# A decoder block: SSD mixer, windowed-average mixer, gates and MLP

A Trainium2 kernel in Tile, and a series of changes to it. Each change is traced through the code, then its result is given.

The kernel runs one layer over 512 tokens plus 16 leading ones: eight SSD groups, a windowed-average mixer over four channel pairs, sigmoid gates, an output projection and a feed-forward part. Weights arrive in host-packed blocks in the order in which the code takes them, and ACT and DVE split nearly all of them, or sums formed from them, into high and low F32R parts so that three PE products stand for one fp32 product. The group loop weaves `ssd(g, cur)` with generators that project the next group, form the output product or prepare differences of `u`. The averaging phase takes pair `POOL_ORDER[0]` through `pool_tile` and the other three through `pool_pair`, a seven-product block scheme whose results `averaged` turns into window means less the tile itself. Tile derives the semaphores from tile accesses, slots of a tag are handed out in the order of first writes, and `tc.issue_after` adds order edges on one engine.

## The inputs

The reference program's inputs, by name, type and shape:

~~~text
x: float32 [1, 512, 1024]
meta_tokens: float32 [16, 1024]
mix_norm_w: float32 [1, 1024]
w_in: float32 [1, 1024, 9248]
b_gate: float32 [1, 2048]
pool_w_group: float32 [1, 4, 256, 256]
pool_scale: float32 [1, 1024]
w_pool_up: float32 [1, 1024, 1024]
conv_w: float32 [1, 4, 4096]
conv_b: float32 [1, 4096]
dt_bias: float32 [1, 32]
a_log: float32 [1, 32]
d_skip: float32 [1, 32]
ssd_norm_w: float32 [1, 2048]
w_ssd_out: float32 [1, 2048, 1024]
w_o: float32 [1, 1024, 1024]
mlp_norm_w: float32 [1, 1024]
w_ff1: float32 [1, 1024, 4096]
w_ff2: float32 [1, 4096, 1024]
final_norm_w: float32 [1024]
~~~

## The kernel

This version passes the check below. Parts that the changes do not touch are left out, as marked.

~~~python
from contextlib import ExitStack, nullcontext
import numpy as np
import concourse.bass as bass
from concourse import mybir
from concourse._compat import with_exitstack
from concourse.masks import make_identity
F32 = mybir.dt.float32
F32R = mybir.dt.float32r
AF = mybir.ActivationFunctionType
ALU = mybir.AluOpType
P = 128
D = 1024
SEQ = 512
NM = 16
L = SEQ + NM
HALF = L // 2
NK = D // P
G = 8
R = 4
HEADS = 32
DI = 2048
FF = 4096
EPS = 1e-5
WIN = (2, 4, 8, 16)
OFF_Z = 1024
OFF_XBC = 3072
OFF_DT = 7168
OFF_GATE = 7200
V_MIX, V_BG, V_PS, V_CW, V_CB, V_DS, V_SN, V_MN, V_DTB, V_AL = (
    0, 8, 24, 32, 160, 192, 208, 224, 232, 233)
V_N = 234
GATES_FIRST = 4
GATE_AT = {1: 4, 2: 5, 3: 6}
POOL_ORDER = (3, 2, 1, 0)
MERGE = (0, 4, 1, 5, 2, 6, 3, 7)
WO_ORDER = [(q, i) for q in ("b11", "b12", "b22") for i in range(2)]
WARM = 9
SKIP = 8
TN = (L - SKIP) // 2
SUMS_AT = (1, 2, 3, 5)
@with_exitstack
def kernel_body(ctx: ExitStack, tc, xT, x, w, vec, fnw, out):
    nc = tc.nc
    act, dve, pe, pool = nc.scalar, nc.vector, nc.tensor, nc.gpsimd
    const = ctx.enter_context(tc.tile_pool(name="const", bufs=1, side="left"))
    wp = ctx.enter_context(tc.tile_pool(name="wp", bufs=4, side="left"))
    dram = ctx.enter_context(tc.tile_pool(name="dram", bufs=1, space=bass.MemoryType.DRAM))
    psa = ctx.enter_context(tc.tile_pool(name="psa", bufs=2, space=bass.MemoryType.PSUM))
    psb = ctx.enter_context(tc.tile_pool(name="psb", bufs=4, space=bass.MemoryType.PSUM))
    nblk = [0]
    def block_tiles():
        b = nblk[0]
        nblk[0] += 1
        return (b, wp.tile([P, 1024], F32, tag="raw", name=f"raw{b}", bufs=3),
                wp.tile([P, 1024], F32R, tag="whi", name=f"whi{b}"),
                wp.tile([P, 1024], F32R, tag="wlo", name=f"wlo{b}"))
    def block_load(t, c):
        nc.sync.dma_start(t[1][:, c], w[t[0], :, c])
    def block_part(t, c):
        block_load(t, c)
        block_split(t, c)
    def block_split(t, c):
        b, raw, hi, lo = t
        act.copy(hi[:, c], raw[:, c])
        dve.tensor_tensor(lo[:, c], raw[:, c], hi[:, c].bitcast(F32), op=ALU.subtract)
    def block():
        t = block_tiles()
        block_part(t, slice(0, 1024))
        return t[2:]
    def raw_block():
        b = nblk[0]
        nblk[0] += 1
        t = wp.tile([P, 1024], F32, tag="raw", name=f"raw{b}", bufs=3)
        nc.sync.dma_start(t, w[b])
        return t
    def split_form(src, c, name):
        hi = wp.tile([P, 1024], F32R, tag="whi", name=f"whi{name}")
        lo = wp.tile([P, 1024], F32R, tag="wlo", name=f"wlo{name}")
        act.copy(hi[:, c], src[:, c])
        dve.tensor_tensor(lo[:, c], src[:, c], hi[:, c].bitcast(F32), op=ALU.subtract)
        return hi, lo
    def units():
        while True:
            hi, lo = block()
            for j in range(NK):
                yield hi[:, j * P : (j + 1) * P], lo[:, j * P : (j + 1) * P]
    def mm3s(ps, pairs, first=True, last=True):
        for n, ((ah, al), (bh, bl)) in enumerate(pairs):
            pe.matmul(ps, ah, bh, start=first and n == 0, stop=False)
            pe.matmul(ps, ah, bl, start=False, stop=False)
        for n, ((ah, al), (bh, bl)) in enumerate(pairs):
            pe.matmul(ps, al, bh, start=False, stop=last and n == len(pairs) - 1)
    ident = const.tile([P, P], F32, name="ident")
    make_identity(nc, ident)
    ones_r = const.tile([P, P], F32R, name="ones_r")
    ones_f = const.tile([P, P], F32, name="ones_f")
    dve.memset(ones_f, 1.0)
    dve.tensor_copy(ones_r, ones_f)
    tri = const.tile([P, P], F32, name="tri")
    pool.affine_select(out=tri, in_=ones_f, compare_op=ALU.is_ge, fill=0.0, base=0,
                       pattern=[[1, P]], channel_multiplier=-1)
    sel = const.tile([P, 2, P], F32, name="sel")
    dve.tensor_copy(sel[:, 0, :], ident[:, P - 1 : P].to_broadcast([P, P]))
    dve.tensor_copy(sel[:, 1, :], ident[:, NM - 1 : NM].to_broadcast([P, P]))
    eps = const.tile([P, 1], F32, name="eps")
    dve.memset(eps, EPS)
    vs = const.tile([P, V_N], F32, name="vs")
    nc.scalar.dma_start(vs, vec)
    def col(off, i, n=P):
        return vs[:n, off + i : off + i + 1]
    dtok = const.tile([P, 2, 4, HEADS], F32, name="dtok")
    dtm = const.tile([NM, 2, HEADS], F32, name="dtm")
    dec = const.tile([P, 4, HEADS], F32, name="dec")
    cdec = const.tile([P, 4, HEADS], F32, name="cdec")
    decm = const.tile([NM, HEADS], F32, name="decm")
    u_stack = ExitStack()
    up = u_stack.enter_context(tc.tile_pool(name="up", bufs=1, side="left"))
    uh = [up.tile([P, 64 + SEQ], F32R, name=f"uh{k}")[:, 64 - NM :] for k in range(NK)]
    ul = [up.tile([P, 64 + SEQ], F32R, name=f"ul{k}")[:, 64 - NM :] for k in range(NK)]
    gc_stack = ExitStack()
    gc = gc_stack.enter_context(tc.tile_pool(name="gc", bufs=2, side="left", reuse_waits="tile"))
    m1p = ctx.enter_context(tc.tile_pool(name="m1p", bufs=1, side="right", reuse_waits="tile"))
    m1 = [m1p.tile([P, SEQ], F32, tag=f"m1_{d}", name=f"m1_{d}") for d in range(NK)]
    def psum2(name):
        return psa.tile([P, 1024], F32, tag="mm", name=name)
    def psum1(name):
        return psb.tile([P, 512], F32, tag="s", name=name)
    def proj_step(outs, k, wblk, rhs):
        wh, wl = (t[:, k * P : (k + 1) * P] for t in wblk)
        for o, c in outs:
            pe.matmul(o, wh, rhs[0][k][:, c], start=k == 0, stop=False)
            pe.matmul(o, wh, rhs[1][k][:, c], start=False, stop=False)
        for o, c in outs:
            pe.matmul(o, wl, rhs[0][k][:, c], start=False, stop=k == NK - 1)
    def proj(outs, wblk, rhs):
        for part in range(2):
            for k in range(NK):
                wt = wblk[part][:, k * P : (k + 1) * P]
                for o, c in outs:
                    pe.matmul(o, wt, rhs[0][k][:, c], start=part == 0 and k == 0, stop=part == 1 and k == NK - 1)
                    if part == 0:
                        pe.matmul(o, wt, rhs[1][k][:, c], start=False, stop=False)
    def wide(ps, skip=0):
        h = (L - skip) // 2
        runs = [(ps[:, 512 - h : 512], slice(skip, skip + h)),
                (ps[:, 512 : 512 + h], slice(skip + h, L))]
        return runs, ps[:, 512 - h : 512 + h]
    def narrow(ps):
        return [(ps, slice(NM, L))]
    pre_stack = ExitStack()
    pre = pre_stack.enter_context(tc.tile_pool(name="pre", bufs=1, side="right"))
    xt = [pre.tile([P, L], F32, name=f"xt{k}") for k in range(NK)]
    xh = [pre.tile([P, 64 + SEQ], F32R, name=f"xh{k}")[:, 64 - NM :] for k in range(NK)]
    xl = [pre.tile([P, 64 + SEQ], F32R, name=f"xl{k}")[:, 64 - NM :] for k in range(NK)]
    pre.tile([P, 24], F32, name="x_pad")
    rsb = pre.tile([P, L], F32, name="rsb")
    q = pre.tile([P, L], F32, name="q")
    X, U = (xh, xl), (uh, ul)
    H = HEADS
    HF = (slice(0, HALF), slice(HALF, L))
# ... lines 161 to 165 left out
    wdt = pre.tile([P, NK, H], F32, name="wdt")
    wB, wC = block_tiles(), block_tiles()
    e32 = pre.tile([P, 2 * H], F32, name="e32")[:, :H]
# ... lines 169 to 174 left out
    def x_load(k):
        nc.sync.dma_start(xt[k], xT[:, k, :])
    def x_split(k):
        act.activation(xh[k], xt[k], AF.Copy, scale=col(V_MIX, k))
        dve.scalar_tensor_tensor(xl[k], xt[k], col(V_MIX, k), xh[k].bitcast(F32),
                                 op0=ALU.mult, op1=ALU.subtract)
    def dt_step(kb):
        for i, run in enumerate(HF):
            for c in range(4):
                k = kb + c
                pe.matmul(pdt[i][c * H : (c + 1) * H, :HALF], wdt[:, k, :], xt[k][:, run],
                          start=kb == 0, stop=kb == 4, skip_group_check=True)
    def bc_step(k):
        proj_step(runsB, k, wB[2:], X)
        proj_step(runsC, k, wC[2:], X)
# ... lines 190 to 200 left out
    def square(k):
        if k == 0:
            act.activation(q, xt[k], AF.Square)
        else:
            s = pre.tile([P, L], F32, tag="sq", name=f"sq{k}", bufs=2)
            act.activation(s, xt[k], AF.Square)
            dve.tensor_tensor(q, q, s, op=ALU.add)
# ... lines 208 to 221 left out
    dts_ = pre.tile([P, L], F32, name="dtp")
# ... lines 223 to 230 left out
    def col_sums(name, qt, n2, tags, bufs=1):
        qh = n2.tile(list(qt.shape), F32R, tag=tags[0], name=f"qh{name}", bufs=bufs)
        ql = n2.tile(list(qt.shape), F32R, tag=tags[1], name=f"ql{name}", bufs=bufs)
        act.copy(qh, qt)
        dve.tensor_tensor(ql, qt, qh.bitcast(F32), op=ALU.subtract)
        return qh, ql
    NT = L // 6
# ... lines 238 to 240 left out
    rs = pre.tile([NT, 6], F32, name="rs")
    rsh = pre.tile([NT, 6], F32R, name="rsh")
    rsl = pre.tile([NT, 6], F32R, name="rsl")
# ... lines 244 to 248 left out
    for t, name in ((rsh, "dgh"), (rsl, "dgl")):
        d = pre.tile([NT, 6, NT], F32R, tag="sq", name=name, bufs=2)
# ... lines 251 to 261 left out
    dp = dts.enter_context(tc.tile_pool(name="dp", bufs=1, side="right"))
    W = P + NM
    def dtile(name):
        return dp.tile([P, W], F32, name=name)
# ... lines 266 to 272 left out
    ea = dp.tile([P, 1], F32, name="ea")
# ... lines 274 to 288 left out
    acs_d = dram.tile([H, SEQ], F32, name="acs_d")
# ... lines 290 to 307 left out
    u_d = [dram.tile([P, 2 * TN], F32, name=f"u_d{k}") for k in range(NK)]
    def norm_u():
        for k in range(NK):
            dve.scalar_tensor_tensor(xt[k], xt[k], col(V_MIX, k), rsb, op0=ALU.mult, op1=ALU.mult)
            nc.gpsimd.dma_start(u_d[k], xt[k][:, SKIP:])
            act.copy(uh[k], xt[k])
            dve.tensor_tensor(ul[k], xt[k], uh[k].bitcast(F32), op=ALU.subtract)
    def conv(dst, src, ct):
        n = dst.shape[-1]
        e = src.shape[-1] - n
        act.activation(dst, src[:, e:], AF.Identity, bias=col(V_CB, ct), scale=col(V_CW, ct * 4 + 3))
        for j in range(1, 4):
            o = max(0, j - e)
            dve.scalar_tensor_tensor(dst[:, o:], src[:, e + o - j : e + n - j],
                                     col(V_CW, ct * 4 + 3 - j), dst[:, o:], op0=ALU.mult, op1=ALU.add)
        act.activation(dst, dst, AF.Silu)
    def group_tiles(g):
        xc = gc.tile([P, 2, L], F32, tag="xc", name=f"xc{g}")
        bt = gc.tile([P, L], F32, tag="bt", name=f"bt{g}")
        ct = gc.tile([P, SEQ], F32, tag="ct", name=f"ct{g}")
        zt = gc.tile([P, 2, SEQ], F32, tag="zt", name=f"zt{g}", bufs=1)
        return xc, bt, ct, zt
    def first_raw(name, ps, skip):
        r = pre.tile([P, L - skip], F32, tag="raw0", name=f"raw0_{name}", bufs=4)
        act.copy(r, ps)
        dve.tensor_tensor(r, r, rsb[:, skip:], op=ALU.mult)
        return r
    def group_proj(g, cur, gate=None):
        first = g == 0
        xc, bt, ct, zt = cur
# ... lines 338 to 350 left out
        for i in range(2):
            with tc.issue_after(done[0].ins) if g == 1 else nullcontext():
                wt = block()
            proj(narrow(ps[:, i * SEQ : (i + 1) * SEQ]), wt, X if first else U)
        zf = zt.rearrange("p i t -> p (i t)")
        if first:
            dve.tensor_tensor(zt, ps.rearrange("p (i t) -> p i t", i=2),
                              rsb[:, NM:].unsqueeze(1).to_broadcast([P, 2, SEQ]), op=ALU.mult)
            act.activation(zf, zf, AF.Silu)
        else:
            act.activation(zf, ps, AF.Silu)
        yield
    def bc(ap, n):
        return ap.unsqueeze(len(ap.shape)).to_broadcast(list(ap.shape) + [n])
    def ssd(g, cur):
        xc, bt, ct, zt = cur
        hs = slice(R * g, R * g + R)
        tok = lambda c: slice(NM + c * P, NM + (c + 1) * P)
        ctok = lambda c: slice(c * P, (c + 1) * P)
        flat = lambda t: t.rearrange("p r d -> p (r d)")
        abc = gs.tile([P, R, SEQ], F32, tag="abc", name=f"abc{g}")
        abc_load[g] = nc.gpsimd.dma_start(abc, acs_d[hs, :].partition_broadcast(P))
        xdt = gs.tile([P, 4, R, 64], F32, tag="xdt", name=f"xdt{g}")
        xdtm = gs.tile([NM, R, 64], F32, tag="xdtm", name=f"xdtm{g}")
        btok = gs.tile([P, 3, P], F32, tag="btok", name=f"btok{g}")
        btm = gs.tile([NM, P], F32, tag="btm", name=f"btm{g}")
        ptb = psum1(f"ptb{g}")
        for c in range(3):
            pe.transpose(ptb[:, c * P : (c + 1) * P], bt[:, tok(c)], ident)
        pe.transpose(ptb[:NM, 3 * P :], bt[:, :NM], ident)
        act.copy(btok.rearrange("p c n -> p (c n)"), ptb[:, : 3 * P])
        act.copy(btm, ptb[:NM, 3 * P :])
        pm = psum1(f"ptm{g}")
        for i in range(2):
            pe.transpose(pm[:NM, i * P : (i + 1) * P], xc[:, i, :NM], ident)
        dve.tensor_tensor(xdtm, pm[:NM, :256].rearrange("p (r d) -> p r d", r=R),
                          bc(dtm[:, 0, hs], 64), op=ALU.mult)
        for b in range(2):
            pt = psum1(f"ptx{g}_{b}")
            for c in range(2):
                for i in range(2):
                    o = c * 256 + i * P
                    pe.transpose(pt[:, o : o + P], xc[:, i, tok(2 * b + c)], ident)
            dve.tensor_tensor(xdt[:, 2 * b : 2 * b + 2, :, :],
                              pt.rearrange("p (c r d) -> p c r d", c=2, r=R),
                              bc(dtok[:, 0, 2 * b : 2 * b + 2, hs], 64), op=ALU.mult)
        xdd = gs.tile([P, 3, R, 64], F32, tag="xdd", name=f"xdd{g}")
        xddm = gs.tile([NM, R, 64], F32, tag="xddm", name=f"xddm{g}")
        dve.tensor_tensor(xddm, xdtm, bc(decm[:, hs], 64), op=ALU.mult)
        dve.tensor_tensor(xdd, xdt[:, :3, :, :], bc(dec[:, :3, hs], 64), op=ALU.mult)
        eb = gs.tile([P, 2, SEQ], F32, tag="eb", name=f"eb{g}")
        ap = abc.rearrange("p (i j) l -> p i j l", j=2)
        for j in range(2):
            js = slice(64 * j, 64 * j + 64)
            act.activation(eb[js, :, :], ap[js, :, j, :], AF.Exp)
        dm = abc.rearrange("p r (c l) -> p r c l", c=4)
        for r in range(R):
            for c in range(4):
                if r < 2:
                    act.activation(dm[:, r, c, :], dm[:, r, c, :], AF.Relu, scale=-1.0,
                                   bias=dtok[:, 1, c, R * g + r : R * g + r + 1])
                else:
                    dve.tensor_scalar(dm[:, r, c, :], dm[:, r, c, :], dtok[:, 1, c, R * g + r : R * g + r + 1],
                                      0.0, op0=ALU.subtract, op1=ALU.min)
        def decay():
            act.activation(abc[:, :2], abc[:, :2], AF.Exp, scale=-1.0)
            return act.activation(abc[:, 2:], abc[:, 2:], AF.Exp)
        if g < G - 1:
            done[g] = decay()
        yield
        pc = psum1(f"pcb{g}")
        for c in range(4):
            pe.matmul(pc[:, c * P : (c + 1) * P], bt[:, tok(c)], ct[:, ctok(c)], start=True, stop=True)
        cbm = gs.tile([P, 4, P], F32, tag="cbm", name=f"cbm{g}")
        dve.tensor_tensor(cbm, pc.rearrange("p (c l) -> p c l", c=4),
                          tri.unsqueeze(1).to_broadcast([P, 4, P]), op=ALU.mult)
        st = [gs.tile([P, R, 64], F32, tag=f"st{c}", name=f"st{c}_{g}") for c in range(4)]
        pss = [psum1(f"pst{g}_{b}") for b in range(2)]
        pv = [pss[c // 2][:, (c % 2) * 256 : (c % 2) * 256 + 256] for c in range(4)]
        pe.matmul(pv[0], btm, flat(xddm), start=True, stop=True)
        for c in range(3):
            pe.matmul(pv[c + 1], btok[:, c, :], xdd[:, c, :, :].rearrange("p r d -> p (r d)"),
# ... lines 433 to 442 left out
        yt = gs.tile([P, 2, SEQ], F32, tag="yt", name=f"yt{g}")
        for i in range(2):
# ... lines 445 to 455 left out
            dve.tensor_tensor(y, po, eb[:, i, :], op=ALU.mult)
            dve.tensor_tensor(y, y, py, op=ALU.add)
            dve.scalar_tensor_tensor(y, xc[:, i, NM:], col(V_DS, 2 * g + i), y,
                                     op0=ALU.mult, op1=ALU.add)
            dve.tensor_tensor(y, y, zt[:, i, :], op=ALU.mult)
            yield
        sq = gs.tile([P, 2, SEQ], F32, tag="eb", name=f"sqg{g}")
        squared[g] = act.activation(sq, yt, AF.Square)
        dve.tensor_tensor(sq[:, 0, :], sq[:, 0, :], sq[:, 1, :], op=ALU.add)
        qh, ql = col_sums(f"g{g}", sq[:, 0, :], gs, ("qh", "ql"))
        yield
        pn = psum1(f"png{g}")
        pe.matmul(pn, ones_r, qh, start=True, stop=False)
        pe.matmul(pn, ones_r, ql, start=False, stop=True)
        rs = gs.tile([P, SEQ], F32, tag="cbm", name=f"rs{g}")
        act.activation(rs, pn, AF.Sqrt, bias=eps, scale=1.0 / 256)
        for c in range(4):
            dve.reciprocal(rs[:, ctok(c)], rs[:, ctok(c)])
        yield
        for i in range(2):
            y = yt[:, i, :]
            dve.scalar_tensor_tensor(y, y, col(V_SN, 2 * g + i), rs, op0=ALU.mult, op1=ALU.mult)
            yh = yp.tile([P, SEQ], F32R, tag="yh", name=f"yh{g}_{i}")
            yl = yp.tile([P, SEQ], F32R, tag="yl", name=f"yl{g}_{i}")
            act.copy(yh, y)
            dve.tensor_tensor(yl, y, yh.bitcast(F32), op=ALU.subtract)
            ys.append((yh, yl))
        yield
    done, abc_load, masked, y_first, squared = {}, {}, {}, {}, {}
    def weave(a, b, n):
        end = object()
        a = [a]
        while a or b:
            for s in [a] + [b] * n:
                if s and next(s[0], end) is end:
                    s.pop(0)
    def gate_pool(d, first=False):
        ps = psum2(f"pgp{d}")[:, :SEQ]
        proj(narrow(ps), block(), X if first else U)
        if first:
            dve.tensor_tensor(m1[d], ps, rsb[:, NM:], op=ALU.mult)
        act.activation(m1[d], m1[d] if first else ps, AF.Sigmoid, bias=col(V_BG, d))
    cur = group_tiles(0)
    gp0 = group_proj(0, cur)
# ... lines 500 to 506 left out
    gs = gc_stack.enter_context(tc.tile_pool(name="gs", bufs=1, side="left", reuse_waits="tile"))
    yp = ctx.enter_context(tc.tile_pool(name="yp", bufs=8, side="right", reuse_waits="tile"))
    acc_stack = ExitStack()
    accp = acc_stack.enter_context(tc.tile_pool(name="accp", bufs=1, side="right", reuse_waits="tile"))
    acc = [accp.tile([P, SEQ], F32, tag=f"acc{d}", name=f"acc{d}") for d in range(NK)]
    ys = []
    def ssd_out(d, ps, ks):
        wh, wl = block()
        cs = [slice(n * P, (n + 1) * P) for n in range(len(ks))]
        mm3s(ps, [((wh[:, c], wl[:, c]), ys[k]) for c, k in zip(cs, ks)])
    def out_half():
        for dd in range(4):
            ps = psum2(f"pso{dd}")
            for i in range(2):
                ssd_out(2 * dd + i, ps[:, i * SEQ : (i + 1) * SEQ], range(8))
                act.copy(acc[2 * dd + i], ps[:, i * SEQ : (i + 1) * SEQ])
                yield
    def out_part():
        un = units()
        for d in range(NK):
            ps = psum2(f"psp{d}")[:, :SEQ]
            mm3s(ps, [(next(un), ys[k]) for k in range(8, 14)])
            dve.tensor_tensor(acc[d], acc[d], ps, op=ALU.add)
            yield
    ts_stack = ExitStack()
    tsp = ts_stack.enter_context(tc.tile_pool(name="tsp", bufs=1, side="right", reuse_waits="tile"))
    t_d = {(n, p, k): dram.tile([P, 2 * TN], F32R, name=f"t_d{n}{p}{k}")
           for n in ("13", "42") for p in "hl" for k in range(4)}
    one, two = slice(0, TN), slice(TN, 2 * TN)
    def sums_of_u(k, g):
        a, b = (tsp.tile([P, 2 * TN], F32, tag=t, name=f"{t}{k}") for t in ("ua", "ub"))
        with tc.issue_after(abc_load[g].ins):
            for t, kk in ((a, k), (b, k + 4)):
                nc.gpsimd.dma_start(t, u_d[kk])
        yield
        with tc.issue_after(masked[g].ins):
            dve.tensor_tensor(a[:, one], a[:, two], a[:, one], op=ALU.subtract)
            dve.tensor_tensor(a[:, two], b[:, two], a[:, two], op=ALU.subtract)
            dve.tensor_tensor(b[:, two], b[:, two], a[:, one], op=ALU.subtract)
            dve.tensor_tensor(b[:, one], b[:, one], b[:, two], op=ALU.subtract)
        yield
        for src, n in ((a, "13"), (b, "42")):
            hi, lo = (tsp.tile([P, 2 * TN], F32R, tag=f"t{p}", name=f"t{p}{n}{k}") for p in "hl")
            if n == "42":
                yield
            with tc.issue_after((y_first if n == "13" else squared)[g].ins):
                act.copy(hi, src)
            dve.tensor_tensor(lo, src, hi.bitcast(F32), op=ALU.subtract)
            nc.gpsimd.dma_start(t_d[n, "h", k], hi)
            nc.gpsimd.dma_start(t_d[n, "l", k], lo)
            yield
    for g in range(G):
        nxt = group_tiles(g + 1) if g + 1 < G else None
        fill = [group_proj(g + 1, nxt, GATE_AT.get(g))] if nxt else [out_part()]
        if g == 4:
            fill = [out_half()] + fill
        if g in SUMS_AT:
            fill.append(sums_of_u(SUMS_AT.index(g), g))
        weave(ssd(g, cur), fill, 2 if g == 4 else 1)
        cur = nxt
    gc_stack.close()
    ts_stack.close()
    gp_stack = ExitStack()
    gtp = gp_stack.enter_context(tc.tile_pool(name="gtp", bufs=2, side="left", reuse_waits="tile"))
    pool_stack = ExitStack()
    gp = pool_stack.enter_context(tc.tile_pool(name="gp", bufs=2, side="left", reuse_waits="tile"))
    tf = pool_stack.enter_context(tc.tile_pool(name="tf", bufs=1, side="left", reuse_waits="tile"))
    yps, last = {}, {}
    def pool_tile(t):
        win = WIN[t // 2]
        ps = psum2(f"pp{t}")
        skip = min(NM - win, NM - 4)
        runs, view = wide(ps, skip)
        proj(runs, block(), U)
        u = gp.tile([P, L], F32, tag="pu", name=f"pu{t}")
        act.copy(u[:, skip:], view)
        return averaged(t, u)
    def averaged(t, u):
        win = WIN[t // 2]
        s, wdt, lo_ = u, 1, min(NM - win, NM - 4)
        while wdt < win:
            o = gp.tile([P, L], F32, tag="pw", name=f"pw{t}_{wdt}")
            lo2 = lo_ + wdt
            dve.tensor_tensor(o[:, lo2:], s[:, lo2:], s[:, lo_ : L - wdt], op=ALU.add)
            s, lo_, wdt = o, lo2, 2 * wdt
        dve.scalar_tensor_tensor(s[:, NM:], s[:, NM:], 1.0 / win, u[:, NM:],
                                 op0=ALU.mult, op1=ALU.subtract)
        ph = gp.tile([P, SEQ], F32R, tag="ph", name=f"ph{t}", bufs=3)
        pl_ = gp.tile([P, SEQ], F32R, tag="pl", name=f"pl{t}", bufs=3)
        act.copy(ph, s[:, NM:])
        dve.tensor_tensor(pl_, s[:, NM:], ph.bitcast(F32), op=ALU.subtract)
        return ph, pl_
    def pool_pair(p):
        a1, a2 = raw_block(), raw_block()
        sm = tf.tile([P, 1024], F32, tag="sm", name=f"sm{p}")
        h1, h2, both = slice(0, 512), slice(512, 1024), slice(0, 1024)
        fa = split_form(a1, both, f"A{p}")
        dve.tensor_tensor(sm[:, h1], a2[:, h1], a2[:, h2], op=ALU.add)
        dve.tensor_tensor(sm[:, h2], sm[:, h1], a1[:, h1], op=ALU.subtract)
        fs = split_form(sm, both, f"S{p}")
        dve.tensor_tensor(a1[:, h1], a1[:, h1], a2[:, h1], op=ALU.subtract)
        dve.tensor_tensor(a1[:, h2], a1[:, h2], sm[:, h2], op=ALU.subtract)
        fd = split_form(a1, both, f"D{p}")
        fb = split_form(a2, h2, f"B{p}")
        r1, r2 = (gp.tile([P, L], F32, tag="pu", name=f"pu{2 * p + i}") for i in range(2))
        x = psum2(f"pxx{p}")[:, :TN]
        y, z = (psum1(f"p{i}{p}")[:, :TN] for i in "yz")
        c1, c2 = slice(SKIP, SKIP + TN), slice(SKIP + TN, L)
        u1, u2 = (lambda k: (uh[k][:, c1], ul[k][:, c1])), (lambda k: (uh[k][:, c2], ul[k][:, c2]))
        form = lambda n, c: lambda k: (T[n, "h", k][:, c], T[n, "l", k][:, c])
        def product(*a):
            with tc.issue_after(last[p].ins) if p in last else nullcontext():
                multiply(*a)
        def multiply(ps, wf, c, f, start, stop, k0=0):
            for low in range(2):
                for k in range(4):
                    wt = wf[low][:, 512 * c + k * P : 512 * c + (k + 1) * P]
                    bh, bl = f(k0 + k)
                    last[p] = pe.matmul(ps, wt, bh, start=start and not low and k == 0,
                                        stop=stop and low == 1 and k == 3, skip_group_check=True)
                    if not low:
                        pe.matmul(ps, wt, bl, start=False, stop=False, skip_group_check=True)
        product(x, fa, 0, u1, True, False)
        act.copy(r1[:, c1], x)
        product(y, fa, 1, u1, True, True, 4)
        dve.tensor_tensor(r1[:, c1], r1[:, c1], y, op=ALU.add)
        product(x, fs, 1, form("42", two), False, False)
        act.copy(r1[:, c2], x)
        product(z, fs, 0, form("13", one), True, False)
        act.copy(r2[:, c2], z)
        product(x, fd, 0, form("13", two), False, False)
        dve.tensor_tensor(r2[:, c2], r2[:, c2], x, op=ALU.add)
        product(z, fd, 1, u2, False, True, 4)
        dve.tensor_tensor(r1[:, c2], r1[:, c2], z, op=ALU.add)
        first = averaged(2 * p, r1)
        product(x, fb, 1, form("42", one), False, True)
        act.copy(r2[:, c1], x)
        return [first, averaged(2 * p + 1, r2)]
    def pool_mix(gi, pooled, wgb):
        ps = [psum1(f"pg{gi}_{j}") for j in range(2)]
        wh, wl = wgb
        for j in range(2):
            os = [(gi % 2) * 512 + k * 256 + j * P for k in range(2)]
            mm3s(ps[j], [((wh[:, o : o + P], wl[:, o : o + P]), pooled[k]) for k, o in enumerate(os)])
        for j in range(2):
            t = 2 * gi + j
            h = yp.tile([P, SEQ], F32R, tag="yh", name=f"yph{t}")
            l = yp.tile([P, SEQ], F32R, tag="yl", name=f"ypl{t}")
            act.activation(h, ps[j], AF.Copy, scale=col(V_PS, t))
            dve.scalar_tensor_tensor(l, ps[j], col(V_PS, t), h.bitcast(F32),
                                     op0=ALU.mult, op1=ALU.subtract)
            yps[t] = (h, l)
    def gate_ssd(d):
        ps = psum1(f"pgs{d}")
        proj(narrow(ps), block(), U)
        gt = gtp.tile([P, SEQ], F32, tag="gt", name=f"gs{d}")
        act.activation(gt, ps, AF.Sigmoid, bias=col(V_BG, NK + d))
        return gt
    T = {i: tf.tile([P, 2 * TN], F32R, name="t{}{}{}".format(*i)) for i in t_d}
    for i, t in T.items():
        nc.gpsimd.dma_start(t, t_d[i])
    pend = [pool_tile(2 * POOL_ORDER[0] + i) for i in range(2)]
    un = units()
    for d in range(NK):
        ps = psum2(f"psl{d}")[:, :SEQ]
        mm3s(ps, [(next(un), ys[k]) for k in (14, 15)])
        dve.tensor_tensor(acc[d], acc[d], ps, op=ALU.add)
    wgb = block()
    gate_pool(NK - 1)
    for n, gi in enumerate(POOL_ORDER):
        if n == 0:
            pool_mix(gi, pend, wgb)
            nxt = pool_pair(POOL_ORDER[1])
            continue
        pend, nxt = nxt, pool_pair(POOL_ORDER[n + 1]) if n < 3 else None
        if n == 2:
            wgb = block()
        if n == 3:
            gts = [gate_ssd(MERGE[0])]
        with tc.issue_after(last[POOL_ORDER[n + 1]].ins) if n < 3 else nullcontext():
            pool_mix(gi, pend, wgb)
    pool_stack.close()
    wo_stack = ExitStack()
    wop = wo_stack.enter_context(tc.tile_pool(name="wop", bufs=1, side="right", reuse_waits="tile"))
    mg_stack = ExitStack()
    mgp = mg_stack.enter_context(tc.tile_pool(name="mgp", bufs=1, side="right", reuse_waits="tile"))
    T1, T2 = slice(0, 256), slice(256, 512)
    F = {}
    def halves(names, src, hi, lo, cs):
        act.copy(hi[:, cs], src)
        dve.tensor_tensor(lo[:, cs], src, hi[:, cs].bitcast(F32), op=ALU.subtract)
        for n, name in enumerate(names):
            c = slice(cs.start + 256 * n, cs.start + 256 * (n + 1))
            F[name] = (hi[:, c], lo[:, c])
    a1h = [mgp.tile([P, SEQ], F32R, name=f"a1h{i}") for i in range(2)]
    a1l = mgp.tile([P, SEQ], F32R, name="a1l")
    def factor11(k, lo):
        hi = a1h[k // 2][:, 256 * (k % 2) : 256 * (k % 2) + 256]
        halves([("A11", k)], acc[k][:, T1], hi, lo, T1)
    def lows(k):
        if k == 0:
            return [mgp.tile([P, SEQ], F32R, name=f"l0_{i}") for i in range(3)]
        return [p.tile([P, SEQ], F32R, tag=f"{t}{d}", name=f"l{k}_{t}{d}")
                for p, t in ((m1p, "m1_"), (accp, "acc")) for d in (k - 1, k + 3)]
    def factors(d):
        k = d % 4
# ... lines 713 to 725 left out
        for names, t, name, lo in ((("S1", "S2"), s12, "sa", ls[0]), (("A12", "A22"), a2, "a2", ls[1]),
                                   (("S4", "S3"), s43, "sb", ls[2])):
            hi = mgp.tile([P, SEQ], F32R, name=f"{name}h{k}")
            halves([(n, k) for n in names], t, hi, lo, slice(0, SEQ))
    woq = {}
    def wo_load(name, i, pool=wop):
        b = nblk[0]
        nblk[0] += 1
        t = pool.tile([P, 1024], F32, name=f"wo{name}_{i}")
        nc.sync.dma_start(t, w[b])
        woq[name, i] = t
    def split(src):
        hi = wp.tile([P, 1024], F32R, tag="whi", name=f"shi{nsplit[0]}")
        lo = wp.tile([P, 1024], F32R, tag="wlo", name=f"slo{nsplit[0]}")
        nsplit[0] += 1
        act.copy(hi, src)
        dve.tensor_tensor(lo, src, hi.bitcast(F32), op=ALU.subtract)
        return hi, lo
    nsplit = [0]
    def wo_sum(o, a, b):
        for i in range(2):
            dve.tensor_tensor(woq[o, i], woq[a, i], woq[b, i], op=ALU.add)
# ... lines 748 to 766 left out
    hp_ = ctx.enter_context(tc.tile_pool(name="hp", bufs=1, side="left", reuse_waits="tile"))
    ht = hp_.tile([P, 4, D], F32, name="ht")
    ssum = hp_.tile([P, 4, 2], F32, name="ssum")
    fw = hp_.tile([P, D], F32, name="fw")
# ... lines 771 to 774 left out
    wo2p = wo2_stack.enter_context(tc.tile_pool(name="wo2p", bufs=1, side="left", reuse_waits="tile"))
    for i in range(2):
        wo_load("b21", i, wo2p)
    vh = [yp.tile([P, SEQ], F32R, tag="yh", name=f"vh{k}") for k in range(NK)]
    vl = [yp.tile([P, SEQ], F32R, tag="yl", name=f"vl{k}") for k in range(NK)]
    def wo_prod(ps, name, wts, start, stop, ts=(0, 1)):
        for low in range(2):
            for t in ts:
                for b, wt in enumerate(wts):
                    for k2 in range(2):
                        k = 2 * b + k2
                        ah, al = (h[:, t * P : (t + 1) * P] for h in F[name, k])
                        m = wt[low][:, k2 * 512 : (k2 + 1) * 512]
                        pe.matmul(ps[t], ah, m, start=bool(start and not low and k == 0), stop=bool(stop and low and k == 3),
                                  skip_group_check=True)
                        if not low:
                            pe.matmul(ps[t], al, m, start=False, stop=False, skip_group_check=True)
    def onto(T, half, pst, op, t=None):
        cs = slice(half * 512, (half + 1) * 512)
        if t is None:
            o = ht[:, 2 * T : 2 * T + 2, cs]
            src = pst.rearrange("p (t d) -> p t d", t=2)
        else:
            o, src = ht[:, 2 * T + t, cs], pst
        dve.tensor_tensor(o, o, src, op=op)
    ADD, SUB = ALU.add, ALU.subtract
    junk = m1[3]
    def square_sums(T, half):
        cs = slice(half * 512, (half + 1) * 512)
        for t in (2 * T, 2 * T + 1):
            act.activation(junk, ht[:, t, cs], AF.Square, accum_out=ssum[:, t, half : half + 1])
    def turn(pts, T, half, ts=(0, 1)):
        for kk in range(4):
            k = 4 * half + kk
            for t in ts:
                o = (kk % 2) * 256 + t * P
                pe.transpose(pts[kk // 2][:, o : o + P], ht[:, 2 * T + t, k * P : (k + 1) * P], ident)
    def turned(pts, T, half):
        for kk in range(4):
            k = 4 * half + kk
            src = pts[kk // 2][:, (kk % 2) * 256 : (kk % 2) * 256 + 256]
            o = slice(256 * T, 256 * T + 256)
            act.activation(vh[k][:, o], src, AF.Copy, scale=col(V_MN, k))
            dve.scalar_tensor_tensor(vl[k][:, o], src, col(V_MN, k), vh[k][:, o].bitcast(F32),
                                     op0=ALU.mult, op1=ALU.subtract)
    def banks(name):
        return [psum1(f"{name}{i}") for i in range(2)]
    def wo_split(name):
        return [split(woq[name, i]) for i in range(2)]
# ... lines 824 to 870 left out
    def ff1_begin(c, f):
        wh, wl = block()
        return psum1(f"pf{c}_{f}"), wh, wl
    def ff1_part(p, ks, first, last):
        ps, wh, wl = p
        cs = [slice(k * P, (k + 1) * P) for k in ks]
        mm3s(ps, [((wh[:, c], wl[:, c]), (vh[k], vl[k])) for c, k in zip(cs, ks)], first, last)
# ... lines 878 to 890 left out
    tmp = ctx.enter_context(tc.tile_pool(name="tmp", bufs=1, side="left", reuse_waits="tile"))
    hid = ctx.enter_context(tc.tile_pool(name="hid", bufs=2, side="right", reuse_waits="tile"))
    fa = ctx.enter_context(tc.tile_pool(name="fa", bufs=1, side="right"))
    qp = ctx.enter_context(tc.tile_pool(name="qp", bufs=6, side="left", reuse_waits="tile"))
    m2 = fa.tile([P, 4], F32, name="m2")
    be = fa.tile([P, 4], F32, name="be")
    fs = fa.tile([P, 4, 3], F32, name="fs")
    A12, A22, A11, S1, S2, S4, S3 = range(7)
    NC = 8
    rel = {}
    def quarter(tag):
        b = nblk[0]
        nblk[0] += 1
        t = qp.tile([P, 1024], F32, tag="quarter", name=f"{tag}{b}")
        nc.sync.dma_start(t, w[b])
        return t
    def ff1_tile(c, f):
# ... lines 908 to 913 left out
        if f == 0:
            rel[c] = tmp.tile([P, 2, 4, 256], F32, tag="relu", name=f"r{c}")
# ... lines 916 to 922 left out
        hh = hid.tile([P, 2, 7, 256], F32R, tag="hh", name=f"hh{c}")
        hl = hid.tile([P, 2, 7, 256], F32R, tag="hl", name=f"hl{c}")
# ... lines 925 to 931 left out
        s = tmp.tile([P, 2, 4, 256], F32, tag="sums", name=f"s{c}")
# ... lines 933 to 938 left out
        rel[c] = (hh, hl)
    def prod(ps, c, seg, wt, first, last, ts=(0, 1)):
        hh, hl = rel[c]
        for low in range(2):
            for t in ts:
                st = slice(t * P, (t + 1) * P)
                for p in range(2):
                    m = wt[low][:, p * 512 : (p + 1) * 512]
                    pe.matmul(ps[t], hh[:, p, seg, st], m, start=bool(first and not low and p == 0),
                              stop=bool(last and low and p == 1), skip_group_check=True)
                    if not low:
                        pe.matmul(ps[t], hl[:, p, seg, st], m, start=False, stop=False, skip_group_check=True)
# ... lines 951 to 954 left out
    def sum_of(a, b, name, out=None):
        t = out if out is not None else qp.tile([P, 1024], F32, tag="quarter", name=name)
        dve.tensor_tensor(t, a, b, op=ADD)
        return t
    def squares(t, c, n):
        act.activation(junk[:, : c.stop - c.start], ht[:, t, c], AF.Square, accum_out=fs[:, t, n : n + 1])
    outs = {}
    def finish(t, n):
        rt = fa.tile([P, 2], F32, name=f"rt{t}")
# ... lines 964 to 983 left out
    def filler():
        if order:
            ff1_tile(*order.pop(0))
# ... lines 987 to 1021 left out
    for t in range(4):
        T, st = t // 2, slice((t % 2) * P, (t % 2 + 1) * P)
        n = 0
        for half in range(2):
            parts = [(0, 512)] if half == 0 or t < 3 else [(0, 256), (256, 256)]
            for a, m in parts:
# ... lines 1028 to 1043 left out
                if t not in outs:
                    outs[t] = tmp.tile([P, D], F32, tag=("relu", "sums")[t % 2], name=f"out{t}")
# ... lines 1046 to 1049 left out
def _weight_blocks(i):
    w_in, w_g, w_up = i["w_in"][0], i["pool_w_group"][0], i["w_pool_up"][0]
    w_so, w_o, f1, f2 = i["w_ssd_out"][0], i["w_o"][0], i["w_ff1"][0], i["w_ff2"][0]
    blocks = []
    def cols(m, c):
        a = m[:, c : c + P]
        return a.reshape(NK, P, P).transpose(1, 0, 2).reshape(P, NK * P)
    def put(b):
        blocks.append(b)
    wdt = w_in[:, OFF_DT : OFF_DT + HEADS].reshape(NK, P, HEADS).transpose(1, 0, 2).reshape(P, NK * HEADS)
    put(np.concatenate([wdt, np.zeros((P, 1024 - NK * HEADS), wdt.dtype)], 1))
    def group(g, gate_d=None):
        for t in (16 + g, 24 + g, 2 * g, 2 * g + 1):
            put(cols(w_in, OFF_XBC + t * P))
        if gate_d is not None:
            gate(gate_d)
        for j in range(2):
            put(cols(w_in, OFF_Z + (2 * g + j) * P))
    def wg(b):
        put(w_g[2 * b : 2 * b + 2].reshape(2, 2, P, 256).transpose(2, 0, 1, 3).reshape(P, 1024))
    def gate(d):
        put(cols(w_in, OFF_GATE + d * P))
    def pieces(ks):
        u = [w_so[k * P : (k + 1) * P, d * P : (d + 1) * P] for d in range(NK) for k in ks]
        return [np.concatenate(u[j : j + NK], 1) for j in range(0, len(u), NK)]
    group(0)
    for d in range(GATES_FIRST):
        gate(d)
    for g in range(G - 1):
        if g == 4:
            for d in range(NK):
                put(cols(w_so[:D], d * P))
        group(g + 1, GATE_AT.get(g))
    blocks += pieces(range(8, 14))
    for t in range(2):
        put(cols(w_in, (2 * POOL_ORDER[0] + t) * P))
    blocks += pieces((14, 15))
    wg(POOL_ORDER[0] // 2)
    gate(NK - 1)
    for n in range(4):
        for k in ((1, 2) if n == 0 else (n + 2,) if n == 1 else ()):
            for i in range(2):
                put(cols(w_in, (2 * POOL_ORDER[k] + i) * P))
        if n == 3:
            gate(NK + MERGE[0])
        if n == 2:
            wg(POOL_ORDER[n] // 2)
    def wo(name, i):
        put(rows(w_o, 2 * (name[1] == "2") + i, int(name[2] == "2")))
    def rows(m, k2, half):
        a = m[k2 * 2 * P : (k2 + 1) * 2 * P, half * 512 : (half + 1) * 512]
        return a.reshape(2, P, 512).transpose(1, 0, 2).reshape(P, 1024)
# ... lines 1102 to 1109 left out
    def quarter(c, k, half):
        a = [f2[(4 * c + 2 * p + k) * P : (4 * c + 2 * p + k + 1) * P, half * 512 : (half + 1) * 512]
             for p in range(2)]
        return np.concatenate(a, 1)
    def quarters(c):
        for k, half in ((1, 0), (1, 1), (0, 1), (0, 0)):
            put(quarter(c, k, half))
    ff = list(range(32))
    def ff1():
        if ff:
            put(cols(f1, ff.pop(0) * P))
# ... lines 1121 to 1127 left out
def _vectors(i):
    c = lambda a: a.reshape(-1, P).T
    cw = i["conv_w"][0]
    parts = [
        c(i["mix_norm_w"][0]), c(i["b_gate"][0]), c(i["pool_scale"][0]),
        cw.T.reshape(32, P, 4).transpose(1, 0, 2).reshape(P, 128),
        c(i["conv_b"][0]), c(np.repeat(i["d_skip"][0], 64)), c(i["ssd_norm_w"][0]),
        c(i["mlp_norm_w"][0]),
        np.tile(i["dt_bias"][0], P // HEADS)[:, None], np.tile(i["a_log"][0], P // HEADS)[:, None],
    ]
    return np.ascontiguousarray(np.concatenate(parts, 1))
def kernel(**inputs):
# ... lines 1140 to 1153 left out
    args = [nc.dram_tensor(n, a.shape, mybir.dt.from_np(a.dtype), kind="ExternalInput").ap()
            for n, a in arrays.items()]
    args.append(nc.dram_tensor("out_dram", (SEQ, D), F32, kind="ExternalOutput").ap())
# ... lines 1157 to 1161 left out
~~~

## The check

Each version is built for the chip and then run in the instruction-level simulator with its race detector on. The run must end, and the outputs must be finite and agree with the reference within bounds. A version can fail by a data race (a PSUM bank conflict among them), a semaphore race, a deadlock, NaN or inf, wrong values, a read of memory that it has not written, or a refusal by the build. The simulator fills memory that was never written with NaN and refuses most reads of bytes that still belong to an earlier tile. Tile gives a tile its slot at its first write; tiles of one tag take their slots in the order in which the code first writes them, while other ready work may be reordered; a deadlock over slots is found when the kernel is built.

## Change 1, to the kernel above

This one passes the check and is taken as given; a later change starts from it.

~~~diff
--- before.py
+++ after.py
@@ -571,7 +571,7 @@
     pool_stack = ExitStack()
     gp = pool_stack.enter_context(tc.tile_pool(name="gp", bufs=2, side="left", reuse_waits="tile"))
     tf = pool_stack.enter_context(tc.tile_pool(name="tf", bufs=1, side="left", reuse_waits="tile"))
-    yps, last = {}, {}
+    yps, last, copied = {}, {}, {}
     def pool_tile(t):
         win = WIN[t // 2]
         ps = psum2(f"pp{t}")
~~~

## Change 2, on top of change 1

~~~diff
--- before.py
+++ after.py
@@ -38,6 +38,8 @@
 SKIP = 8
 TN = (L - SKIP) // 2
 SUMS_AT = (1, 2, 3, 5)
+PARTS = ([(d, range(8, 12)) for d in range(2)] + [(d, range(12, 14)) for d in range(2)]
+         + [(d, range(8, 14)) for d in range(2, NK)])
 @with_exitstack
 def kernel_body(ctx: ExitStack, tc, xT, x, w, vec, fnw, out):
     nc = tc.nc
@@ -379,7 +381,7 @@
             pe.transpose(ptb[:, c * P : (c + 1) * P], bt[:, tok(c)], ident)
         pe.transpose(ptb[:NM, 3 * P :], bt[:, :NM], ident)
         act.copy(btok.rearrange("p c n -> p (c n)"), ptb[:, : 3 * P])
-        act.copy(btm, ptb[:NM, 3 * P :])
+        b_meta[g] = act.copy(btm, ptb[:NM, 3 * P :])
         pm = psum1(f"ptm{g}")
         for i in range(2):
             pe.transpose(pm[:NM, i * P : (i + 1) * P], xc[:, i, :NM], ident)
@@ -397,7 +399,7 @@
         xdd = gs.tile([P, 3, R, 64], F32, tag="xdd", name=f"xdd{g}")
         xddm = gs.tile([NM, R, 64], F32, tag="xddm", name=f"xddm{g}")
         dve.tensor_tensor(xddm, xdtm, bc(decm[:, hs], 64), op=ALU.mult)
-        dve.tensor_tensor(xdd, xdt[:, :3, :, :], bc(dec[:, :3, hs], 64), op=ALU.mult)
+        x_decayed[g] = dve.tensor_tensor(xdd, xdt[:, :3, :, :], bc(dec[:, :3, hs], 64), op=ALU.mult)
         eb = gs.tile([P, 2, SEQ], F32, tag="eb", name=f"eb{g}")
         ap = abc.rearrange("p (i j) l -> p i j l", j=2)
         for j in range(2):
@@ -481,7 +483,7 @@
             dve.tensor_tensor(yl, y, yh.bitcast(F32), op=ALU.subtract)
             ys.append((yh, yl))
         yield
-    done, abc_load, masked, y_first, squared = {}, {}, {}, {}, {}
+    done, abc_load, masked, y_first, squared, b_meta, x_decayed = {}, {}, {}, {}, {}, {}, {}
     def weave(a, b, n):
         end = object()
         a = [a]
@@ -522,11 +524,24 @@
                 act.copy(acc[2 * dd + i], ps[:, i * SEQ : (i + 1) * SEQ])
                 yield
     def out_part():
-        un = units()
-        for d in range(NK):
-            ps = psum2(f"psp{d}")[:, :SEQ]
-            mm3s(ps, [(next(un), ys[k]) for k in range(8, 14)])
-            dve.tensor_tensor(acc[d], acc[d], ps, op=ALU.add)
+        def pieces():
+            for n in range(6):
+                t = block_tiles()
+                block_load(t, slice(0, 1024))
+                with tc.issue_after(b_meta[G - 1].ins) if n == 1 else nullcontext():
+                    act.copy(t[2], t[1])
+                with tc.issue_after(x_decayed[G - 1].ins) if n == 1 else nullcontext():
+                    dve.tensor_tensor(t[3], t[1], t[2].bitcast(F32), op=ALU.subtract)
+                for j in range(NK):
+                    c = slice(j * P, (j + 1) * P)
+                    yield t[2][:, c], t[3][:, c]
+        un, ps = pieces(), {}
+        for d, ks in PARTS:
+            if d not in ps:
+                ps[d] = psum2(f"psp{d}")[:, :SEQ]
+            mm3s(ps[d], [(next(un), ys[k]) for k in ks], ks[0] == 8, ks[-1] == 13)
+            if ks[-1] == 13:
+                dve.tensor_tensor(acc[d], acc[d], ps[d], op=ALU.add)
             yield
     ts_stack = ExitStack()
     tsp = ts_stack.enter_context(tc.tile_pool(name="tsp", bufs=1, side="right", reuse_waits="tile"))
@@ -578,7 +593,7 @@
         skip = min(NM - win, NM - 4)
         runs, view = wide(ps, skip)
         proj(runs, block(), U)
-        u = gp.tile([P, L], F32, tag="pu", name=f"pu{t}")
+        u = gp.tile([P, L], F32, tag="pu", name=f"pu{t}", bufs=4)
         act.copy(u[:, skip:], view)
         return averaged(t, u)
     def averaged(t, u):
@@ -591,9 +606,12 @@
             s, lo_, wdt = o, lo2, 2 * wdt
         dve.scalar_tensor_tensor(s[:, NM:], s[:, NM:], 1.0 / win, u[:, NM:],
                                  op0=ALU.mult, op1=ALU.subtract)
+        return t, s
+    def pooled_halves(t, s, copied=None):
         ph = gp.tile([P, SEQ], F32R, tag="ph", name=f"ph{t}", bufs=3)
         pl_ = gp.tile([P, SEQ], F32R, tag="pl", name=f"pl{t}", bufs=3)
-        act.copy(ph, s[:, NM:])
+        with tc.issue_after(copied.ins) if copied is not None else nullcontext():
+            act.copy(ph, s[:, NM:])
         dve.tensor_tensor(pl_, s[:, NM:], ph.bitcast(F32), op=ALU.subtract)
         return ph, pl_
     def pool_pair(p):
@@ -608,7 +626,7 @@
         dve.tensor_tensor(a1[:, h2], a1[:, h2], sm[:, h2], op=ALU.subtract)
         fd = split_form(a1, both, f"D{p}")
         fb = split_form(a2, h2, f"B{p}")
-        r1, r2 = (gp.tile([P, L], F32, tag="pu", name=f"pu{2 * p + i}") for i in range(2))
+        r1, r2 = (gp.tile([P, L], F32, tag="pu", name=f"pu{2 * p + i}", bufs=4) for i in range(2))
         x = psum2(f"pxx{p}")[:, :TN]
         y, z = (psum1(f"p{i}{p}")[:, :TN] for i in "yz")
         c1, c2 = slice(SKIP, SKIP + TN), slice(SKIP + TN, L)
@@ -633,7 +651,7 @@
         product(x, fs, 1, form("42", two), False, False)
         act.copy(r1[:, c2], x)
         product(z, fs, 0, form("13", one), True, False)
-        act.copy(r2[:, c2], z)
+        copied[p] = act.copy(r2[:, c2], z)
         product(x, fd, 0, form("13", two), False, False)
         dve.tensor_tensor(r2[:, c2], r2[:, c2], x, op=ALU.add)
         product(z, fd, 1, u2, False, True, 4)
@@ -665,7 +683,7 @@
     T = {i: tf.tile([P, 2 * TN], F32R, name="t{}{}{}".format(*i)) for i in t_d}
     for i, t in T.items():
         nc.gpsimd.dma_start(t, t_d[i])
-    pend = [pool_tile(2 * POOL_ORDER[0] + i) for i in range(2)]
+    pend = [pooled_halves(*pool_tile(2 * POOL_ORDER[0] + i)) for i in range(2)]
     un = units()
     for d in range(NK):
         ps = psum2(f"psl{d}")[:, :SEQ]
@@ -683,6 +701,7 @@
             wgb = block()
         if n == 3:
             gts = [gate_ssd(MERGE[0])]
+        pend = [pooled_halves(*a, copied[POOL_ORDER[n + 1]] if n < 3 else None) for a in pend]
         with tc.issue_after(last[POOL_ORDER[n + 1]].ins) if n < 3 else nullcontext():
             pool_mix(gi, pend, wgb)
     pool_stack.close()
@@ -1069,8 +1088,8 @@
         put(w_g[2 * b : 2 * b + 2].reshape(2, 2, P, 256).transpose(2, 0, 1, 3).reshape(P, 1024))
     def gate(d):
         put(cols(w_in, OFF_GATE + d * P))
-    def pieces(ks):
-        u = [w_so[k * P : (k + 1) * P, d * P : (d + 1) * P] for d in range(NK) for k in ks]
+    def pieces(parts):
+        u = [w_so[k * P : (k + 1) * P, d * P : (d + 1) * P] for d, ks in parts for k in ks]
         return [np.concatenate(u[j : j + NK], 1) for j in range(0, len(u), NK)]
     group(0)
     for d in range(GATES_FIRST):
@@ -1080,10 +1099,10 @@
             for d in range(NK):
                 put(cols(w_so[:D], d * P))
         group(g + 1, GATE_AT.get(g))
-    blocks += pieces(range(8, 14))
+    blocks += pieces(PARTS)
     for t in range(2):
         put(cols(w_in, (2 * POOL_ORDER[0] + t) * P))
-    blocks += pieces((14, 15))
+    blocks += pieces([(d, (14, 15)) for d in range(NK)])
     wg(POOL_ORDER[0] // 2)
     gate(NK - 1)
     for n in range(4):
~~~

The change reorders the `out_part` products by `PARTS`, pins one weight split behind recorded instructions, and moves the pooled hi/lo split into a later `pooled_halves`, with four `pu` slots. Two things are to be checked: whether host blocks, PSUM start and stop flags and `ys` entries follow one order, and whether each `pw` result survives until `pooled_halves` without slot waits and `issue_after` edges closing a cycle.

`PARTS` lists 4 + 4 + 2 + 2 + 36 = 48 pairs (d, k). Host `pieces(PARTS)` packs them eight to a block, and the kernel's six blocks are walked by `next(un)` beside `ys[k]` in that same order. `ks[0] == 8` starts and `ks[-1] == 13` stops each d once. Tiles d = 0 and 1 are open together in the two `mm` slots, which share no bank. `weave` runs `ssd(7, cur)` to its first `yield` before `out_part`, so `b_meta[7]` and `x_decayed[7]` exist, and both edges point at earlier code.

At n = 1 the `ph` copies wait for `copied[1]`. Meanwhile t = 4's last `pw` tile and t = 5's first hold both `pw` slots, so t = 5's `pu` tile stays live. `copied[1]` writes t = 3; `pu` order is 6, 7, 4, 5, 2, 3. The final operations of `averaged` freed 6 and 7, so 2 and 3 have slots. `copied[1]` runs, t = 4's `pw` is split and freed, and t = 5 finishes. For `copied[0]`, t = 0 and 1 take the slots of 4 and 5; n = 3 has no edge.

Verdict: it passes the check.

Result: the version passed the check.

## Change 3, on top of change 2

~~~diff
--- before.py
+++ after.py
@@ -604,9 +604,9 @@
             lo2 = lo_ + wdt
             dve.tensor_tensor(o[:, lo2:], s[:, lo2:], s[:, lo_ : L - wdt], op=ALU.add)
             s, lo_, wdt = o, lo2, 2 * wdt
-        dve.scalar_tensor_tensor(s[:, NM:], s[:, NM:], 1.0 / win, u[:, NM:],
+        dve.scalar_tensor_tensor(u[:, NM:], s[:, NM:], 1.0 / win, u[:, NM:],
                                  op0=ALU.mult, op1=ALU.subtract)
-        return t, s
+        return t, u
     def pooled_halves(t, s, copied=None):
         ph = gp.tile([P, SEQ], F32R, tag="ph", name=f"ph{t}", bufs=3)
         pl_ = gp.tile([P, SEQ], F32R, tag="pl", name=f"pl{t}", bufs=3)
~~~

The change makes the last operation of `averaged` write into `u` instead of `s`, and returns `u` to be split later by `pooled_halves`. Two things are to be checked: whether writing `u[:, NM:]` while reading the same range as an operand gives the intended values, and whether four `pu` slots suffice when each `u` lives until `pooled_halves` reads it.

The final `dve.scalar_tensor_tensor` reads `s[:, NM:]` and `u[:, NM:]` and writes `u[:, NM:]`: the same 512 columns at the same offset, so each element's result replaces only the element it came from. The Trainium skill's page "VectorE: DVE Perf Modes" allows the split two-port stream only where no second tensor needs port 1, and here one does. The width-1 level also reads `u`, but `s` descends from that level, so that read is over. `pool_pair` finishes writing `r1` and `r2` before each goes to `averaged`.

The `pu` tiles are first written for t = 6, 7, 4, 5, 2, 3, 0, 1. Tiles 6 and 7 are split at once with no edge, so their two slots go to 2 and 3 while 4 and 5 wait for `copied[1]`. That copy writes t = 3, which has its slot. Then 4 and 5 are split and freed for 0 and 1, and `copied[0]` releases 2 and 3. No `pw` tile waits for `pooled_halves` any longer, because `averaged` now consumes each itself. Four slots suffice and the edges close no circle.

Verdict: it passes the check.

Result: the version passed the check.

## Change 4, on top of change 2

~~~diff
--- before.py
+++ after.py
@@ -593,7 +593,7 @@
         skip = min(NM - win, NM - 4)
         runs, view = wide(ps, skip)
         proj(runs, block(), U)
-        u = gp.tile([P, L], F32, tag="pu", name=f"pu{t}", bufs=4)
+        u = gp.tile([P, L], F32, tag="pu", name=f"pu{t}")
         act.copy(u[:, skip:], view)
         return averaged(t, u)
     def averaged(t, u):
@@ -626,7 +626,7 @@
         dve.tensor_tensor(a1[:, h2], a1[:, h2], sm[:, h2], op=ALU.subtract)
         fd = split_form(a1, both, f"D{p}")
         fb = split_form(a2, h2, f"B{p}")
-        r1, r2 = (gp.tile([P, L], F32, tag="pu", name=f"pu{2 * p + i}", bufs=4) for i in range(2))
+        r1, r2 = (gp.tile([P, L], F32, tag="pu", name=f"pu{2 * p + i}") for i in range(2))
         x = psum2(f"pxx{p}")[:, :TN]
         y, z = (psum1(f"p{i}{p}")[:, :TN] for i in "yz")
         c1, c2 = slice(SKIP, SKIP + TN), slice(SKIP + TN, L)
~~~

The change drops `bufs=4` from both `pu` allocations, so the tag takes the default of pool `gp`, two slots. Two things are to be checked: whether the next pair's `r1` and `r2` can get `pu` slots without waiting on work that waits on them through `copied`, and whether the `pw` slots let both `averaged` calls finish while earlier results await `pooled_halves`.

Pair 2 puts t = 4 and 5 into the two `pu` slots. `averaged` returns `s`, a `pw` tile, so a `pu` tile is free once the final operation of its `averaged` has read it. Three levels for t = 4 fit two alternating `pw` slots, so its `pu` slot passes to t = 2, pair 1's `r1`. Pair 1's `r2`, t = 3, cannot follow it there yet, as `r1` still lacks the second product on `z`, which comes after `copied[1]`; it needs the slot of t = 5, which waits for `averaged(2 * p + 1, r2)` of pair 2 to end.

For t = 5 the window is 8, again three levels. The returned width-4 `pw` tile of t = 4 holds one slot, and the width-1 tile of t = 5 takes the other. The width-2 tile must be written while the width-1 tile is still read, so it needs t = 4's slot. That slot is freed by `pooled_halves`, whose `act.copy` is ordered after `copied[1]`. `copied[1]` is `act.copy(r2[:, c2], z)`, the first write of t = 3, which waits for t = 5's `pu` slot. That slot waits for the width-2 tile, so the circle is closed and the build cannot order the kernel.

Verdict: it deadlocks.

Result: the version deadlocked.

~~~text
DeadlockException: Deadlock detected!
Tile pw5_2_5222 (needed by I-5223, InstTensorTensor from kernel.py::605) is waiting for a slot of tag 'pw' of pool 'gp' (bufs=2); all of that tag's slots are held by pw4_4_5204, pw5_1_5220.
Tile raw83_5552 (needed by I-5555, InstDMACopy from kernel.py::60) is waiting for a slot of tag 'raw' of pool 'wp' (bufs=3); all of that tag's slots are held by raw80_5388, raw81_5390, raw82_5515.
Tile pu3_5253 (needed by I-5308, InstTensorCopy from kernel.py::654) is waiting for a slot of tag 'pu' of pool 'gp' (bufs=2); all of that tag's slots are held by pu2_5252, pu5_5118.
Tile whiS0_5399 (needed by I-5401, InstTensorCopy from kernel.py::81) is waiting for a slot of tag 'whi' of pool 'wp' (bufs=4); all of that tag's slots are held by whi74_5033, whiA0_5393, whiB1_5248, whiD1_5244.
[cut]
~~~

## Change 5, on top of change 2

~~~diff
--- before.py
+++ after.py
@@ -593,7 +593,7 @@
         skip = min(NM - win, NM - 4)
         runs, view = wide(ps, skip)
         proj(runs, block(), U)
-        u = gp.tile([P, L], F32, tag="pu", name=f"pu{t}", bufs=4)
+        u = gp.tile([P, L], F32, tag="pu", name=f"pu{t}")
         act.copy(u[:, skip:], view)
         return averaged(t, u)
     def averaged(t, u):
@@ -604,9 +604,9 @@
             lo2 = lo_ + wdt
             dve.tensor_tensor(o[:, lo2:], s[:, lo2:], s[:, lo_ : L - wdt], op=ALU.add)
             s, lo_, wdt = o, lo2, 2 * wdt
-        dve.scalar_tensor_tensor(s[:, NM:], s[:, NM:], 1.0 / win, u[:, NM:],
+        dve.scalar_tensor_tensor(u[:, NM:], s[:, NM:], 1.0 / win, u[:, NM:],
                                  op0=ALU.mult, op1=ALU.subtract)
-        return t, s
+        return t, u
     def pooled_halves(t, s, copied=None):
         ph = gp.tile([P, SEQ], F32R, tag="ph", name=f"ph{t}", bufs=3)
         pl_ = gp.tile([P, SEQ], F32R, tag="pl", name=f"pl{t}", bufs=3)
@@ -626,7 +626,7 @@
         dve.tensor_tensor(a1[:, h2], a1[:, h2], sm[:, h2], op=ALU.subtract)
         fd = split_form(a1, both, f"D{p}")
         fb = split_form(a2, h2, f"B{p}")
-        r1, r2 = (gp.tile([P, L], F32, tag="pu", name=f"pu{2 * p + i}", bufs=4) for i in range(2))
+        r1, r2 = (gp.tile([P, L], F32, tag="pu", name=f"pu{2 * p + i}") for i in range(2))
         x = psum2(f"pxx{p}")[:, :TN]
         y, z = (psum1(f"p{i}{p}")[:, :TN] for i in "yz")
         c1, c2 = slice(SKIP, SKIP + TN), slice(SKIP + TN, L)
~~~

The change returns the `pu` tag to the two slots of pool `gp` and makes `averaged` write its result into `u` and return it. Two things are to be checked: whether the final operation may overwrite `u[:, NM:]` while reading it, and whether the next pair's `r1` and `r2` can get slots given when `pooled_halves` releases each `u`.

The final `dve.scalar_tensor_tensor` reads `u[:, NM:]` as its last operand and writes the same 512 columns at the same offset. Every result lands on the element it was computed from, and the only other reader of `u` in `averaged`, the width-1 level, precedes it through the chain of `s`. The overwrite is in order. Its effect is on lifetime: `u` is now what `averaged` returns, so its slot is held until `pooled_halves` has copied and subtracted it.

Tag `pu` has two slots. Tiles 6 and 7 are split at once and free them, and pair 2's t = 4 and 5 take both. At n = 1 `pool_pair(1)` comes first in the code, and its `act.copy(r1[:, c1], x)` is the first write of t = 2: two slots held, none free. Either slot is freed only by `pooled_halves` of t = 4 or 5, whose `act.copy(ph, s[:, NM:])` is ordered after `copied[1]`. `copied[1]` is the first write of t = 3, which follows t = 2 in the tag and needs a slot too. Tile 2 waits for 4, 4 for `copied[1]`, and `copied[1]` for 2: a deadlock.

Verdict: it deadlocks.

Result: the version deadlocked.

~~~text
DeadlockException: Deadlock detected!
Tile pu2_5252 (needed by I-5269, InstTensorCopy from kernel.py::648) is waiting for a slot of tag 'pu' of pool 'gp' (bufs=2); all of that tag's slots are held by pu4_5117, pu5_5118.
Tile whiA0_5393 (needed by I-5395, InstTensorCopy from kernel.py::81) is waiting for a slot of tag 'whi' of pool 'wp' (bufs=4); all of that tag's slots are held by whi74_5033, whiB1_5248, whiD1_5244, whiS1_5238.
Tile raw83_5552 (needed by I-5555, InstDMACopy from kernel.py::60) is waiting for a slot of tag 'raw' of pool 'wp' (bufs=3); all of that tag's slots are held by raw80_5388, raw81_5390, raw82_5515.
If the tiles on a line above must be live at the same time, raise bufs= for their tag or give some of them another tag.
  line 1176, in kernel: with tile.TileContext(nc) as tc:
~~~
